# A change to a kernel

A Trainium2 kernel in Tile for eight cores. Each change is traced through the code before it is run; then its result is given, and at the end why.

## The inputs

From the reference program:

~~~python
D_MODEL = 1024
BATCH = 1
SEQ = 1024
DEPTH = 1
GRID_W = 64
CTX_LEN = 256
N_MIXERS = 3
NORM_EPS = 1e-6
MOD_CHUNKS = 6
SHORT_CONV_WIDTH = 4
SHORT_CONV_PAD = (2, 1)
LRU_WIDTH = 1280
LRU_BLOCKS = 10
LRU_BLOCK = LRU_WIDTH // LRU_BLOCKS
RG_C = 8.0
HGRN_HEAD_DIM = 128
HGRN_HEADS = D_MODEL // HGRN_HEAD_DIM
HGRN_CHUNK = 32
SSD_INNER = 2 * D_MODEL
SSD_HEAD_DIM = 64
SSD_HEADS = SSD_INNER // SSD_HEAD_DIM
SSD_GROUPS = 8
SSD_HPG = SSD_HEADS // SSD_GROUPS
SSD_STATE = 128
SSD_BC = SSD_GROUPS * SSD_STATE
SSD_CONV_DIM = SSD_INNER + 2 * SSD_BC
SSD_CHUNK = 64
FFN_HIDDEN = 2816
FFN_CONV = 3
kernel_name = 'hybrid_rglru_hgrn2_ssd_convffn_dit'
~~~

The reference program's inputs, by name, type and shape, before any split over the cores:

~~~text
x: bfloat16 [1, 1024, 1024]
c: bfloat16 [1, 1024]
ctx: bfloat16 [1, 256, 1024]
c_ctx: bfloat16 [1024]
mod_w: bfloat16 [1, 1024, 6144]
mod_b: bfloat16 [1, 6144]
ffn_w_up: bfloat16 [1, 1024, 5632]
ffn_conv_w: bfloat16 [1, 3, 3, 5632]
ffn_conv_b: bfloat16 [1, 5632]
ffn_w_down: bfloat16 [1, 2816, 1024]
lru_w_in: bfloat16 [1, 1024, 2560]
lru_conv_w: bfloat16 [1, 4, 1280]
lru_conv_b: bfloat16 [1, 1280]
lru_gate_w: bfloat16 [1, 2, 2, 10, 128, 128]
lru_gate_b: bfloat16 [1, 2, 2, 10, 128]
lru_lambda: bfloat16 [1, 2, 1280]
lru_w_out: bfloat16 [1, 1280, 1024]
hgrn_lb_logits: bfloat16 [1, 2, 1024]
hgrn_w_in: bfloat16 [0, 1024, 5120]
hgrn_norm_w: bfloat16 [0, 128]
hgrn_w_out: bfloat16 [0, 1024, 1024]
ssd_w_in: bfloat16 [0, 1024, 6208]
ssd_conv_w: bfloat16 [0, 4, 4096]
ssd_conv_b: bfloat16 [0, 4096]
ssd_dt_bias: bfloat16 [0, 2, 32]
ssd_a_log: bfloat16 [0, 2, 32]
ssd_d: bfloat16 [0, 32]
ssd_norm_w: bfloat16 [0, 2048]
ssd_w_out: bfloat16 [0, 2048, 1024]
final_norm_w: bfloat16 [1024]
~~~

## The kernel

This version passes the check below.

~~~python
import numpy as np
import ml_dtypes
from concourse import mybir
import concourse.bass as bass
from concourse.libnrt import PhysicalAddress, get_dma_mask_from_physical, logical_to_physical_core_id
BF = mybir.dt.bfloat16
F32 = mybir.dt.float32
A = mybir.ActivationFunctionType
O = mybir.AluOpType
G = [list(range(8))]
EPS = 1e-6
def input_shard_spec():
    ax = ("core_a", "core_b", "hbm")
    return {"x": (None, ax, None), "ctx": (None, ax, None)}
def _tables():
    t = np.zeros((128, 192), np.float32)
    t[:, :128] = np.eye(128)
    t[:, 128:160] = np.tile(np.eye(32), (4, 1))
    for dx in range(3):
        for par, rows in enumerate(((3, 0, None, 6), (0, None, 6, 3))):
            for pr, r in enumerate(rows):
                if r is not None:
                    t[r + dx, 160 + 13 * par + 3 * pr + dx] = 1.0
    t[9, 172] = 1.0
    t[9, 185] = 1.0
    return t.astype(ml_dtypes.bfloat16)
def kernel(tc, ins, outs):
    nc = tc.nc
    out = outs[0]
    V, S, P, T, SY = nc.vector, nc.scalar, nc.gpsimd, nc.tensor, nc.sync
    tab = nc.inline_tensor(_tables(), name="tab")
    gb_dram = nc.dram_tensor("gb_dram", [8, 32, 128], BF)
    m2_dram = nc.dram_tensor("m2_dram", [8, 1, 512], BF)
    per = tc.sbuf_pool(name="per", bufs=1)
    pool = per.__enter__()
    bigp = tc.sbuf_pool(name="bigp", bufs=1)
    bp = bigp.__enter__()
    def at(kb, shape, dt, name):
        return bp.tile(shape, dt, name=name, offset=int(kb * 1024))
    ident = pool.tile([128, 192], BF, name="ident")
    eye32 = ident[:, 128:160]
    r1 = pool.tile([16, 128], BF, name="r1")
    rmb = pool.tile([2, 128], BF, name="rmb")
    r2 = pool.tile([18, 128], BF, name="r2")
    mb2 = pool.tile([1, 512], BF, name="mb2")
    gw = pool.tile([128, 4, 128], BF, name="gw")
    gwb = pool.tile([128, 4, 32], BF, name="gwb")
    sel = pool.tile([128, 32], BF, name="sel")
    xown = pool.tile([128, 1024], BF, name="xown")
    frow = pool.tile([10, 704], BF, name="frow")
    mw1 = at(145.5, [128, 8, 256], BF, "mw1")
    mw2 = at(102, [128, 8, 512], BF, "mw2")
    wx = at(128, [128, 8, 256], BF, "wx")
    wy = at(132, [128, 8, 160], BF, "wy")
    wup = at(68, [128, 8, 704], BF, "wup")
    cown = at(157.5, [32, 1024], BF, "cown")
    ms = tc.manual_schedule()
    ms.__enter__()
    SY.dma_start(out=xown[:], in_=ins["x"][0, :, :])
    SY.dma_start(out=cown[:], in_=ins["ctx"][0, :, :])
    S.dma_start(out=r1[0:8, :], in_=ins["c"][0, :].rearrange("(k p) -> k p", p=128))
    S.dma_start(out=r1[8:16, :], in_=ins["c_ctx"][:].rearrange("(k p) -> k p", p=128))
    S.dma_start(out=ident[:], in_=tab[:, :])
    pid = SY.partition_id()
    ppid = P.partition_id()
    hq = pid // 4
    phq = ppid // 4
    warm = pool.tile([128, 1], F32, name="warm")
    V.memset(warm[:], 0.0)
    th = pool.tile([128, 16], F32, name="th")
    S.activation(out=th[:, 0:1], in_=warm[:], func=A.Tanh)
    spid = S.partition_id()
    P.dma_start(out=rmb[:], in_=ins["mod_b"][0, bass.ds(256 * ppid, 256)].rearrange("(k p) -> k p", p=128))
    SY.dma_start(out=mw1[:], in_=ins["mod_w"][0, :, bass.ds(256 * pid, 256)].rearrange("(k p) f -> p k f", p=128))
    wv = ins["lru_w_in"][0]
    S.dma_start(out=wx[:, :, 0:128], in_=wv[:, bass.ds(1280 + 128 * spid, 128)].rearrange("(k p) f -> p k f", p=128))
    SY.dma_start(out=wx[:, :, 128:256], in_=wv[:, bass.ds(2304 + 128 * hq, 128)].rearrange("(k p) f -> p k f", p=128))
    gbv = ins["lru_gate_b"][0].rearrange("d g k c -> (d g) (k c)")
    P.dma_start(out=r2[0:4, :], in_=ins["lru_conv_w"][0, :, bass.ds(128 * ppid, 128)])
    P.dma_start(out=r2[4:5, :], in_=ins["lru_conv_b"][0:1, bass.ds(128 * ppid, 128)])
    P.dma_start(out=r2[5:9, :], in_=gbv[:, bass.ds(128 * ppid, 128)])
    P.dma_start(out=r2[9:11, :], in_=ins["lru_lambda"][0, :, bass.ds(128 * ppid, 128)])
    SY.dma_start(out=r2[11:15, :], in_=ins["lru_conv_w"][0, :, bass.ds(1024 + 128 * hq, 128)])
    SY.dma_start(out=r2[15:16, :], in_=ins["lru_conv_b"][0:1, bass.ds(1024 + 128 * hq, 128)])
    gbv2 = ins["lru_gate_b"][0].rearrange("d g k c -> g d (k c)")
    SY.dma_start(
        out=r2[16:17, :].rearrange("o (g d c) -> o g d c", g=2, d=2),
        in_=gbv2[:, :, bass.ds(1024 + 32 * pid, 32)].unsqueeze(0),
    )
    for g in range(2):
        SY.dma_start(
            out=r2[17:18, 64 * g : 64 * g + 64].rearrange("o (d c) -> o d c", d=2),
            in_=ins["lru_lambda"][0:1, :, bass.ds(1024 + 32 * pid, 32)],
        )
    fv = ins["ffn_conv_w"][0].rearrange("a b (e f) -> (a b) e f", e=2)
    SY.dma_start(out=frow[0:9, :].rearrange("t (e f) -> t e f", e=2), in_=fv[:, :, bass.ds(352 * pid, 352)])
    fb = ins["ffn_conv_b"][0:1, :].rearrange("o (e f) -> o e f", e=2)
    SY.dma_start(out=frow[9:10, :].rearrange("t (e f) -> t e f", e=2), in_=fb[:, :, bass.ds(352 * pid, 352)])
    gwv = ins["lru_gate_w"][0].rearrange("d g k i j -> (d g) k i j")
    def mixer_loads():
        SY.dma_start(out=gw[:], in_=gwv[:, bass.ds(pid, 1), :, :].rearrange("e o i j -> i (e o) j"))
        SY.dma_start(
            out=gwb[:],
            in_=gwv[:, bass.ds(8 + hq, 1), :, bass.ds(32 * (pid % 4), 32)].rearrange("e o i j -> i (e o) j"),
        )
        SY.dma_start(out=sel[:], in_=tab[:, bass.ds(32 * (pid % 4), 32)])
        SY.dma_start(out=wy[:, :, 0:128], in_=wv[:, bass.ds(128 * pid, 128)].rearrange("(k p) f -> p k f", p=128))
        SY.dma_start(out=wy[:, :, 128:160], in_=wv[:, bass.ds(1024 + 32 * pid, 32)].rearrange("(k p) f -> p k f", p=128))
        SY.dma_start(out=mb2[:], in_=ins["mod_b"][0:1, bass.ds(2048 + 512 * pid, 512)])
        SY.dma_start(out=mw2[:], in_=ins["mod_w"][0, :, bass.ds(2048 + 512 * pid, 512)].rearrange("(k p) f -> p k f", p=128))
        for e in range(2):
            SY.dma_start(
                out=wup[:, :, 352 * e : 352 * e + 352],
                in_=ins["ffn_w_up"][0, :, bass.ds(2816 * e + 352 * pid, 352)].rearrange("(k p) f -> p k f", p=128),
            )
        SY.dma_start(out=wout[0][:], in_=ins["lru_w_out"][0, 0:640, :].rearrange("(k p) f -> p k f", p=128))
    wout = [at(92 + 10 * h, [128, 5, 1024], BF, f"wout{h}") for h in range(2)]
    with tc.psum_pool(name="ps1", bufs=1) as pp:
        def bank(name="pb", tag="pb"):
            return pp.tile([128, 512], F32, name=name, tag=tag, bufs=6 if tag == "pb" else 2)
        def bankbf():
            return pp.tile([128, 1024], BF, name="pbb", tag="pb", bufs=6)
        def heat(n_, rhs):
            pw_ = bank("heat")
            for _ in range(n_):
                T.matmul(pw_[:], lhsT=ident[:, 0:128], rhs=rhs, start=True, stop=True)
        ss = pool.tile([128, 2], F32, name="ss")
        V.memset(ss[:], 1.0)
        nhalf = pool.tile([128, 2], F32, name="nhalf")
        V.memset(nhalf[:], -0.5)
        quarter = pool.tile([128, 1], F32, name="quarter")
        V.memset(quarter[:], 0.25 * (1.0 + 2.0**-22))
        junk = at(159.5, [128, 1024], BF, "junk")
        junk2 = at(161.5, [32, 1024], BF, "junk2")
        S.activation(out=junk[:], in_=xown[:], func=A.Square, accum_out=ss[:, 0:1])
        c1 = pool.tile([128, 18], F32, name="c1")
        ps = bank()
        T.matmul(ps[:, 0:16], lhsT=r1[:], rhs=ident[0:16, 0:16], start=True, stop=True)
        T.matmul(ps[:, 16:18], lhsT=rmb[:], rhs=ident[0:2, 0:2], start=True, stop=True)
        V.tensor_copy(out=c1[:, 0:16], in_=ps[:, 0:16])
        S.activation(out=th[:], in_=c1[:, 0:16], func=A.Tanh, scale=0.5)
        V.tensor_tensor_reduce(out=junk2[:], in0=cown[:], in1=cown[:], scale=1.0, scalar=0.0, op0=O.mult, op1=O.add, accum_out=ss[0:32, 1:2])
        V.tensor_scalar(out=ss[:], in0=ss[:], scalar1=1.0 / 1024, scalar2=EPS, op0=O.mult, op1=O.add)
        P.tensor_tensor(out=ss[:], in0=ss[:], in1=nhalf[:], op=O.pow)
        V.tensor_scalar(out=th[:], in0=th[:], scalar1=0.5, scalar2=0.5, op0=O.mult, op1=O.add)
        sil = pool.tile([128, 2, 8], BF, name="sil")
        V.tensor_tensor(out=sil[:].rearrange("p v k -> p (v k)"), in0=th[:], in1=c1[:, 0:16], op=O.mult)
        V.tensor_copy(out=c1[:, 16:18], in_=ps[:, 16:18])
        psm = bank()
        for i in range(2):
            for k in range(8):
                T.matmul(psm[:, 2 * i : 2 * i + 2], lhsT=mw1[:, k, 128 * i : 128 * i + 128], rhs=sil[:, :, k], start=(k == 0), stop=(k == 7))
        xs = at(163.5, [128, 1024], BF, "xs")
        cs = at(165.5, [32, 1024], BF, "cs")
        V.tensor_scalar(out=xs[:], in0=xown[:], scalar1=ss[:, 0:1], scalar2=None, op0=O.mult)
        V.tensor_scalar(out=cs[:], in0=cown[:], scalar1=ss[0:32, 1:2], scalar2=None, op0=O.mult)
        md = pool.tile([128, 2, 2], F32, name="md")
        V.tensor_tensor(out=md[:], in0=psm[:, 0:4].rearrange("p (i v) -> p i v", v=2), in1=c1[:, 16:18].unsqueeze(2).to_broadcast([128, 2, 2]), op=O.add)
        xg = [at(167.5 + 1.25 * h, [128, 4, 160], BF, f"xg{h}") for h in range(2)]
        pts = [bankbf() for _ in range(2)]
        for h in range(2):
            for k in range(4):
                kk = 4 * h + k
                T.transpose(pts[h][:, 128 * k : 128 * k + 128], xs[:, 128 * kk : 128 * kk + 128], ident[:, 0:128])
            for k in range(4):
                kk = 4 * h + k
                T.transpose(pts[h][:, 512 + 32 * k : 544 + 32 * k], cs[:, 128 * kk : 128 * kk + 128], ident[0:32, 0:32])
            V.tensor_copy(out=xg[h][:, :, 0:128], in_=pts[h][:, 0:512].rearrange("p (k f) -> p k f", k=4))
            S.activation(out=xg[h][:, :, 128:160], in_=pts[h][:, 512:640].rearrange("p (k f) -> p k f", k=4), func=A.Identity)
        heat(7, xs[:, 0:512])
        mall = pool.tile([128, 8, 4], F32, name="mall")
        xall = [at(48 + 10 * h, [128, 8, 4, 160], BF, f"xall{h}") for h in range(2)]
        with tc.collective(replica_groups=G, shared_outs=[mall[:], xall[0][:], xall[1][:]], sems=3) as cc:
            n = [0, 0, 0]
            n[0] = cc.remote_dma_broadcast_einops(mall[:], md[:].rearrange("p i v -> p (i v)"), remote_sem=cc.sems[0], repeat="R p f -> S p R f")
            for h in range(2):
                n[1 + h] = cc.remote_dma_broadcast_einops(
                    xall[h][:].rearrange("p r k t -> p r (k t)"), xg[h][:].rearrange("p k t -> p (k t)"), remote_sem=cc.sems[1 + h], repeat="R p f -> S p R f"
                )
            cc.wait_inc(cc.sems[0], n[0], acquire=[mall[:]])
            for h in range(2):
                cc.wait_inc(cc.sems[1 + h], n[1 + h], acquire=[xall[h][:]])
        mv = mall[:].rearrange("p r (i v) -> p (r i) v", v=2)
        def xlat(k, r0, nr):
            return xall[k // 4][:, r0 : r0 + nr, k % 4, 0:128]
        def xctx(k):
            return xall[k // 4][:, :, k % 4, 128:160]
        V.tensor_copy(out=gw[0:1, 0, 0:1], in_=xg[1][0:1, 0, 0:1])
        mixer_loads()
        ps = bank()
        c2 = pool.tile([128, 18], F32, name="c2")
        T.matmul(ps[:, 0:18], lhsT=r2[:], rhs=ident[0:18, 0:18], start=True, stop=True)
        V.tensor_copy(out=c2[:], in_=ps[:, 0:18])
        lam = pool.tile([128, 3], F32, name="lam")
        lt = pool.tile([128, 3], F32, name="lt")
        nc4 = pool.tile([128, 3], F32, name="nc4")
        V.tensor_copy(out=lam[:, 0:2], in_=c2[:, 9:11])
        V.tensor_copy(out=lam[:, 2:3], in_=c2[:, 17:18])
        S.activation(out=lt[:], in_=lam[:], func=A.Abs)
        S.activation(out=lt[:], in_=lt[:], func=A.Exp, scale=-1.0)
        S.activation(out=lt[:], in_=lt[:], func=A.Ln, bias=1.0)
        S.activation(out=th[:, 0:1], in_=warm[:], func=A.Tanh)
        gbh = pool.tile([128, 5], F32, name="gbh")
        V.tensor_scalar(out=gbh[:, 0:4], in0=c2[:, 5:9], scalar1=0.5, scalar2=None, op0=O.mult)
        V.tensor_scalar(out=gbh[:, 4:5], in0=c2[:, 16:17], scalar1=0.5, scalar2=None, op0=O.mult)
        V.tensor_scalar(out=lam[:], in0=lam[:], scalar1=-1.0, scalar2=0.0, op0=O.mult, op1=O.max)
        sh = pool.tile([128, 8, 2], BF, name="sh")
        V.tensor_copy(out=sh[:], in_=mv[:, 0:8, :])
        sc1 = pool.tile([128, 8, 2], F32, name="sc1")
        V.tensor_scalar(out=sc1[:], in0=mv[:, 8:16, :], scalar1=1.0, scalar2=None, op0=O.add)
        wl = at(134.75, [128, 8, 416], BF, "wl")
        wc = at(141.5, [128, 8, 256], BF, "wc")
        for k in range(8):
            V.tensor_scalar(out=wl[:, k, 0:256], in0=wx[:, k, :], scalar1=sc1[:, k, 0:1], scalar2=None, op0=O.mult)
            V.tensor_scalar(out=wc[:, k, :], in0=wx[:, k, :], scalar1=sc1[:, k, 1:2], scalar2=None, op0=O.mult)
        cdiag = pool.tile([128, 8, 128], BF, name="cdiag")
        for w in range(2):
            for k in range(4):
                V.tensor_scalar(out=cdiag[:, 4 * w + k, :], in0=ident[:, 0:128], scalar1=c2[:, 11 * w + k : 11 * w + k + 1], scalar2=None, op0=O.mult)
        V.tensor_tensor(out=lt[:], in0=lt[:], in1=lam[:], op=O.add)
        V.tensor_scalar(out=nc4[:], in0=lt[:], scalar1=-4.0, scalar2=None, op0=O.mult)
        psb = bank()
        for w in range(2):
            for k in range(8):
                T.matmul(psb[:, 2 * w : 2 * w + 2], lhsT=wx[:, k, 128 * w : 128 * w + 128], rhs=sh[:, k, :], start=(k == 0), stop=(k == 7))
        bias = pool.tile([128, 8], F32, name="bias")
        V.tensor_copy(out=bias[:, 0:4], in_=psb[:, 0:4])
        PAIRS = [(0, 1), (2, 3), (4, 5), (6, 7), (8, 9), (10, 21), (11, 12), (13, 14), (15, 16), (17, 18), (19, 20)]
        fdg = at(79.25, [128, 11, 3, 4, 32], BF, "fdg")
        def build_fdg(b0, b1):
            for b in range(b0, b1):
                P.tensor_tensor(
                    out=fdg[:, b, :, :, :].rearrange("p x r c -> p r x c"),
                    in0=eye32.unsqueeze(1).unsqueeze(1).to_broadcast([128, 4, 3, 32]),
                    in1=fw[:, b, 0:12].rearrange("p (r x) -> p r x", x=3).unsqueeze(3).to_broadcast([128, 4, 3, 32]),
                    op=O.mult,
                )
        CH = [(0, 512, 2), (512, 512, 514), (1024, 256, 1029)]
        px = [[None] * 3, [None] * 3]
        def xproj(w, h, cis=(0, 1, 2)):
            for ci in cis:
                t0, n, b0 = CH[ci]
                if h == 0:
                    px[w][ci] = bank(tag="pq" if w and ci < 2 else "pb")
                for k in range(4 * h, 4 * h + 4):
                    if t0 == 1024:
                        lw, rh = wc[:, k, 128 * w : 128 * w + 128], xctx(k)
                    else:
                        lw, rh = wl[:, k, 128 * w : 128 * w + 128], xlat(k, t0 // 128, 4)
                    T.matmul(px[w][ci][:, 0:n], lhsT=lw, rhs=rh, start=(k == 0), stop=(k == 7))
                if h == 1:
                    c = 2 * w + (1 if t0 == 1024 else 0)
                    V.tensor_scalar(out=xbs[w][:, b0 : b0 + n], in0=px[w][ci][:, 0:n], scalar1=bias[:, c : c + 1], scalar2=None, op0=O.add)
        xbs, xc3s = [], []
        for w in range(2):
            xb = at(165.5 + 2.75 * w, [128, 1288], BF, f"xb{w}")
            P.memset(xb[:, 0:2], 0.0)
            P.memset(xb[:, 1026:1029], 0.0)
            P.memset(xb[:, 1285:1288], 0.0)
            xbs.append(xb)
            xc3s.append(at(171 + 3 * w, [128, 1280], BF, f"xc{w}"))
        def conv1(w, ci):
            cb = c2[:, 4:5] if w == 0 else c2[:, 15:16]
            t0, n, b0 = CH[ci]
            pc = bank()
            for k in range(4):
                T.matmul(pc[:, 0:n], lhsT=cdiag[:, 4 * w + k, :], rhs=xbs[w][:, b0 - 2 + k : b0 - 2 + k + n], start=(k == 0), stop=(k == 3))
            o = 0 if t0 == 1024 else 256 + t0
            V.tensor_scalar(out=xc3s[w][:, o : o + n], in0=pc[:, 0:n], scalar1=cb, scalar2=None, op0=O.add)
        trs = [at(32 + 5 * u, [128, 1280], F32, f"tr{u}") for u in range(3)]
        gxs = [at(149.5 + 2.5 * u, [128, 1280], BF, f"gx{u}") for u in range(3)]
        avs = [None, None, None]
        tis = [at(157.5 + 2.5 * u, [128, 1280], BF, f"ti{u}") for u in range(2)] + [at(162.5, [128, 1280], BF, "sq2u")]
        def expo(u):
            np_ = 64 if u == 2 else 128
            avs[u] = at(112 + 5 * u, [128, 1280], F32, f"av{u}")
            S.activation(out=avs[u][0:np_, :], in_=trs[u][0:np_, :], func=A.Exp, scale=nc4[0:np_, u : u + 1], bias=nc4[0:np_, u : u + 1])
            if u < 2:
                P.tensor_tensor(out=trs[u][:], in0=avs[u][:], in1=avs[u][:], op=O.mult)
            else:
                S.activation(out=trs[2][0:64, 0:640], in_=avs[2][0:64, 0:640], func=A.Square)
                P.tensor_tensor(out=trs[2][0:64, 640:1280], in0=avs[2][0:64, 640:1280], in1=avs[2][0:64, 640:1280], op=O.mult)
        def gateA(u, ci):
            t0, n, b0 = CH[ci]
            src = 0 if t0 == 1024 else 256 + t0
            o = src if u == 0 else t0
            rh = xc3s[0][:, src : src + n]
            pr = bank()
            pi = pr[:, 256:512] if n == 256 else bank()[:]
            T.matmul(pr[:, 0:n], lhsT=gw[:, 2 * u, :], rhs=rh, start=True, stop=True)
            T.matmul(pi[:, 0:n], lhsT=gw[:, 2 * u + 1, :], rhs=rh, start=True, stop=True)
            S.activation(out=trs[u][:, o : o + n], in_=pr[:, 0:n], func=A.Tanh, scale=0.5, bias=gbh[:, 2 * u : 2 * u + 1])
            S.activation(out=tis[u][:, o : o + n], in_=pi[:, 0:n], func=A.Tanh, scale=0.5, bias=gbh[:, 2 * u + 1 : 2 * u + 2])
        def gxA(u):
            if u == 0:
                V.scalar_tensor_tensor(out=gxs[0][:], in0=tis[0][:], scalar=1.0, in1=xc3s[0][:], op0=O.add, op1=O.mult)
            else:
                V.scalar_tensor_tensor(out=gxs[1][:, 0:1024], in0=tis[1][:, 0:1024], scalar=1.0, in1=xc3s[0][:, 256:1280], op0=O.add, op1=O.mult)
                V.scalar_tensor_tensor(out=gxs[1][:, 1024:1280], in0=tis[1][:, 1024:1280], scalar=1.0, in1=xc3s[0][:, 0:256], op0=O.add, op1=O.mult)
        BCH = [(0, 256, 0, 0), (256, 512, 256, 768), (768, 512, 768, 256)]
        def gateB(ci):
            n0, n, fs, bs = BCH[ci]
            xc = xc3s[1]
            fr, br = xc[:, fs : fs + n], xc[:, bs : bs + n][:, ::-1]
            pr = bank()
            psl = bank()
            for g in range(2):
                for d in range(2):
                    T.matmul(pr[64 * g + 32 * d : 64 * g + 32 * d + 32, 0:n], lhsT=gwb[:, 2 * d + g, :], rhs=(br if d else fr), start=True, stop=True, tile_position=(0, 64 * g + 32 * d))
            for d in range(2):
                T.matmul(psl[64 + 32 * d : 96 + 32 * d, 0:n], lhsT=sel[:], rhs=(br if d else fr), start=True, stop=True, tile_position=(0, 64 + 32 * d))
            S.activation(out=trs[2][:, n0 : n0 + n], in_=pr[:, 0:n], func=A.Tanh, scale=0.5, bias=gbh[:, 4:5])
            V.scalar_tensor_tensor(out=gxs[2][0:64, n0 : n0 + n], in0=trs[2][64:128, n0 : n0 + n], scalar=1.0, in1=psl[64:128, 0:n], op0=O.add, op1=O.mult)
        xproj(0, 0)
        xproj(1, 0, (2, 0))
        for k in range(8):
            P.tensor_scalar(out=wl[:, k, 256:416], in0=wy[:, k, :], scalar1=sc1[:, k, 0:1], scalar2=None, op0=O.mult)
        xproj(0, 1, (2, 0))
        conv1(0, 2)
        xproj(0, 1, (1,))
        gateA(0, 2)
        gateA(1, 2)
        xproj(1, 1, (2,))
        conv1(0, 0)
        conv1(0, 1)
        gateA(0, 0)
        gateA(0, 1)
        pcf = bank()
        for P_, bl in enumerate(PAIRS):
            for q in range(2):
                for r in range(2):
                    c0 = 64 * q + 32 * r
                    T.matmul(
                        pcf[c0 : c0 + 32, 13 * P_ : 13 * P_ + 13],
                        lhsT=frow[:, 32 * bl[q] : 32 * bl[q] + 32],
                        rhs=ident[0:10, 160 + 13 * r : 173 + 13 * r],
                        start=True,
                        stop=True,
                        tile_position=(0, c0),
                    )
        fw = pool.tile([128, 11, 13], BF, name="fw")
        V.tensor_copy(out=fw[:].rearrange("p b t -> p (b t)"), in_=pcf[:, 0:143])
        fcb = pool.tile([128, 6, 2], F32, name="fcb")
        b1 = pcf[:, 0:143].rearrange("p (b t) -> p b t", t=13)
        for q in range(2):
            V.tensor_copy(out=fcb[0:64, 0:6, q], in_=b1[64 * q : 64 * q + 64, 0:11:2, 12])
            V.tensor_copy(out=fcb[64:128, 0:5, q], in_=b1[64 * q : 64 * q + 64, 1:10:2, 12])
        V.tensor_copy(out=fcb[64:128, 5, 1:2], in_=b1[64:128, 5, 12:13])
        build_fdg(0, 4)
        expo(0)
        xproj(1, 1, (0,))
        gateA(1, 0)
        gateA(1, 1)
        gxA(0)
        xproj(1, 0, (1,))
        xproj(1, 1, (1,))
        expo(1)
        gxA(1)
        psr = bank()
        for k in range(8):
            T.matmul(psr[0:1, :], lhsT=sil[:, 0, k : k + 1], rhs=mw2[:, k, :], start=(k == 0), stop=(k == 7))
        md2 = pool.tile([1, 512], BF, name="md2")
        V.tensor_tensor(out=md2[:], in0=psr[0:1, :], in1=mb2[:], op=O.add)
        with tc.collective(replica_groups=G, shared_outs=[m2_dram[:, :, :]], sems=1) as cc:
            n = cc.remote_dma_broadcast_einops(m2_dram[:, :, :], md2[:], remote_sem=cc.sems[0], repeat="R p f -> S R p f")
            cc.wait_inc(cc.sems[0], n, acquire=[m2_dram[:, :, :]])
        m2 = m2_dram[:, :, :].rearrange("r o f -> (r o f)")
        gbc1 = at(145.5, [128, 1024], BF, "gbc1")
        gbc2 = at(147.5, [128, 256], BF, "gbc2")
        r3 = pool.tile([16, 128], BF, name="r3")
        SY.dma_start(out=wout[1][:], in_=ins["lru_w_out"][0, 640:1280, :].rearrange("(k p) f -> p k f", p=128))
        SY.dma_start(out=gbc1[:], in_=m2[0:1024].unsqueeze(0).to_broadcast([128, 1024]))
        SY.dma_start(out=r3[:], in_=m2[1024:3072].rearrange("(k p) -> k p", p=128))
        fnw = pool.tile([128, 256], BF, name="fnw")
        for c in range(4):
            SY.dma_start(out=gbc2[32 * c : 32 * c + 32, :], in_=m2[3072 + 256 * c : 3328 + 256 * c].unsqueeze(0).to_broadcast([32, 256]))
            SY.dma_start(out=fnw[32 * c : 32 * c + 32, :], in_=ins["final_norm_w"][256 * c : 256 * c + 256].unsqueeze(0).to_broadcast([32, 256]))
        for ci in (2, 0):
            conv1(1, ci)
        hs = [at(2.5 * u, [128, 1280], BF, f"hh{u}") for u in range(3)]
        gya = at(165.5, [128, 1024], BF, "gya")
        gyb = at(167.5, [32, 1024], BF, "gyb")
        hb2 = at(169.5, [32, 1024], BF, "hb2")
        gB = at(173.5, [32, 1024], BF, "gB")
        gA = at(171.5, [128, 1024], BF, "gA")
        fold = pool.tile([128, 4, 32], F32, name="fold")
        P.tensor_copy(out=fold[:], in_=eye32.unsqueeze(1).to_broadcast([128, 4, 32]))
        epsc = pool.tile([128, 1], F32, name="epsc")
        P.memset(epsc[:], EPS)
        S.activation(out=tis[0][0:128, :], in_=trs[0][0:128, :], func=A.Sqrt, scale=-0.25, bias=quarter[0:128, :])
        S.activation(out=tis[1][0:128, :], in_=trs[1][0:128, :], func=A.Sqrt, scale=-0.25, bias=quarter[0:128, :])
        V.tensor_tensor(out=gxs[0][:], in0=gxs[0][:], in1=tis[0][:], op=O.mult)
        conv1(1, 1)
        V.tensor_tensor_scan(out=hs[0][:], data0=avs[0][:], data1=gxs[0][:], initial=0.0, op0=O.mult, op1=O.add)
        P.tensor_tensor(out=gxs[1][:], in0=gxs[1][:], in1=tis[1][:], op=O.mult)
        for ci in range(3):
            gateB(ci)
        expo(2)
        psb2 = bank()
        for k in range(8):
            T.matmul(psb2[:, 0:2], lhsT=wy[:, k, 0:128], rhs=sh[:, k, :], start=(k == 0), stop=(k == 7))
        for k in range(8):
            T.matmul(psb2[0:32, 2:4], lhsT=wy[:, k, 128:160], rhs=sh[:, k, :], start=(k == 0), stop=(k == 7))
        pyb = bank()
        for k in range(8):
            for j in range(4):
                T.matmul(pyb[32 * j : 32 * j + 32, 0:256], lhsT=wl[:, k, 384:416], rhs=xlat(k, 2 * j, 2), start=(k == 0), stop=(k == 7), tile_position=(0, 32 * j))
        pya = []
        for t0 in (0, 512):
            py = bank(tag="pq")
            for k in range(8):
                T.matmul(py[:], lhsT=wl[:, k, 256:384], rhs=xlat(k, t0 // 128, 4), start=(k == 0), stop=(k == 7))
            pya.append(py)
        S.activation(out=tis[2][0:64, :], in_=trs[2][0:64, :], func=A.Sqrt, scale=-0.25, bias=quarter[0:64, :])
        V.tensor_tensor_scan(out=hs[1][:, ::-1], data0=avs[1][:, ::-1], data1=gxs[1][:, ::-1], initial=0.0, op0=O.mult, op1=O.add)
        P.tensor_tensor(out=gA[:], in0=hs[0][:, 256:1280], in1=hs[1][:, 0:1024], op=O.add)
        V.tensor_copy(out=bias[:, 4:6], in_=psb2[:, 0:2])
        for j in range(4):
            V.tensor_copy(out=bias[32 * j : 32 * j + 32, 6:7], in_=psb2[0:32, 2:3])
        V.tensor_tensor(out=gxs[2][0:64, :], in0=gxs[2][0:64, :], in1=tis[2][0:64, :], op=O.mult)
        V.tensor_tensor_scan(out=hs[2][0:64, :], data0=avs[2][0:64, :], data1=gxs[2][0:64, :], initial=0.0, op0=O.mult, op1=O.add)
        for e in range(2):
            S.activation(out=gya[:, 512 * e : 512 * e + 512], in_=pya[e][:], func=A.Gelu_apprx_tanh, bias=bias[:, 4:5])
        for j in range(4):
            S.activation(out=gyb[:, 256 * j : 256 * j + 256], in_=pyb[32 * j : 32 * j + 32, 0:256], func=A.Gelu_apprx_tanh, bias=bias[32 * j : 32 * j + 32, 6:7])
        V.tensor_tensor(out=gA[:], in0=gA[:], in1=gya[:], op=O.mult)
        for e in range(2):
            tt = slice(512 * e, 512 * e + 512)
            S.activation(out=hb2[:, tt], in_=hs[2][32:64, 256:1280][:, ::-1][:, tt], func=A.Identity)
            V.tensor_tensor(out=gB[:, tt], in0=hs[2][0:32, 256 + 512 * e : 768 + 512 * e], in1=hb2[:, tt], op=O.add)
            V.tensor_tensor(out=gB[:, tt], in0=gB[:, tt], in1=gyb[:, tt], op=O.mult)
        heat(12, hs[1][:, 0:512])
        build_fdg(4, 11)
        gall = at(136, [128, 2, 128], BF, "gall")
        gallA = at(138.5, [128, 8, 128], BF, "gallA")
        with tc.collective(replica_groups=G, shared_outs=[gallA[:], gb_dram[:, :, :]], sems=2) as cc:
            n0 = cc.remote_dma_broadcast_einops(gallA[:], gA[:].rearrange("c (s t) -> c s t", s=8), remote_sem=cc.sems[0], rearrange="R c S t -> S c R t")
            n1 = cc.remote_dma_broadcast_einops(gb_dram[:, :, :], gB[:].rearrange("c (s t) -> c s t", s=8), remote_sem=cc.sems[1], rearrange="R c S t -> S R c t")
            cc.wait_inc(cc.sems[0], n0, acquire=[gallA[:]])
            cc.wait_inc(cc.sems[1], n1, acquire=[gb_dram[:, :, :]])
        SY.dma_start(out=gall[:], in_=gb_dram[:, :, :].rearrange("(h q) c t -> (q c) h t", h=2))
        wd = [at(16 * g, [128, 8, 1024], BF, f"wd{g}") for g in range(3)]
        wdv = ins["ffn_w_down"][0].rearrange("(r c) f -> c r f", r=8)
        def loadwd(g, h, after):
            m = 128 if g < 2 else 96
            V.tensor_copy(out=wd[g][0:1, 4 * h, 0:1], in_=after)
            SY.dma_start(out=wd[g][0:m, 4 * h : 4 * h + 4, :], in_=wdv[128 * g : 128 * g + m, 4 * h : 4 * h + 4, :])
        pr3 = bank()
        T.matmul(pr3[:, 0:16], lhsT=r3[:], rhs=ident[0:16, 0:16], start=True, stop=True)
        m3 = pool.tile([128, 16], F32, name="m3")
        V.tensor_copy(out=m3[:, 0:8], in_=pr3[:, 0:8])
        V.tensor_scalar(out=m3[:, 8:16], in0=pr3[:, 8:16], scalar1=1.0, scalar2=None, op0=O.add)
        loadwd(0, 0, gallA[0:1, 0, 0:1])
        loadwd(0, 1, gallA[0:1, 0, 0:1])
        x1 = at(149.5, [128, 1024], F32, "x1")
        tmp = at(153.5, [128, 1024], F32, "tmp")
        junk3 = at(161.5, [128, 1024], BF, "junk3")
        sq2 = pool.tile([128, 4], F32, name="sq2")
        pos = [bank() for _ in range(2)]
        for part in (range(8), range(8, 10)):
            for hf in range(2):
                for i in part:
                    lt_ = gall[:, i - 8, :] if i >= 8 else gallA[:, i, :]
                    T.matmul(pos[hf][:], lhsT=lt_, rhs=wout[i // 5][:, i % 5, 512 * hf : 512 * hf + 512], start=(i == 0), stop=(i == 9))
        ub = at(48, [128, 11, 9, 66], BF, "ub")
        P.memset(ub[:, :, :, 0:1], 0.0)
        P.memset(ub[:, :, :, 65:66], 0.0)
        for q in range(2):
            P.memset(ub[64 * q : 64 * q + 32, :, 8, 1:65], 0.0)
            P.memset(ub[64 * q + 32 : 64 * q + 64, :, 0, 1:65], 0.0)
        S.activation(out=th[:, 0:1], in_=warm[:], func=A.Sqrt)
        sl = [slice(0, 512), slice(512, 1024)]
        for hf in range(2):
            V.tensor_tensor(out=tmp[:, sl[hf]], in0=pos[hf][:], in1=gbc1[:, sl[hf]], op=O.mult)
            (P if hf == 0 else V).tensor_tensor(out=x1[:, sl[hf]], in0=tmp[:, sl[hf]], in1=xown[:, sl[hf]], op=O.add)
            S.activation(out=junk3[:, sl[hf]], in_=x1[:, sl[hf]], func=A.Square, accum_out=sq2[:, hf : hf + 1])
        V.tensor_scalar(out=sq2[:, 2:3], in0=sq2[:, 0:1], scalar1=1.0 / 1024, scalar2=EPS, op0=O.mult, op1=O.add)
        S.activation(out=sq2[:, 3:4], in_=sq2[:, 1:2], func=A.Sqrt, scale=1.0 / 1024, bias=sq2[:, 2:3])
        V.reciprocal(out=sq2[:, 2:3], in_=sq2[:, 3:4])
        S.activation(out=th[:, 0:1], in_=warm[:], func=A.Silu)
        x1n = at(140.5, [128, 1024], BF, "x1n")
        h2 = [at(142.5 + 0.5 * j, [128, 2, 128], BF, f"h2{j}") for j in range(4)]
        h2all = [at(112 + 4 * j, [128, 8, 2, 128], BF, f"h2all{j}") for j in range(4)]
        for hf in range(2):
            V.tensor_scalar(out=x1n[:, sl[hf]], in0=x1[:, sl[hf]], scalar1=sq2[:, 2:3], scalar2=None, op0=O.mult)
        for hf in range(2):
            pt = bankbf()
            for k in range(4):
                kk = 4 * hf + k
                T.transpose(pt[:, 128 * k : 128 * k + 128], x1n[:, 128 * kk : 128 * kk + 128], ident[:, 0:128])
            for k in range(4):
                kk = 4 * hf + k
                if hf == 0:
                    V.tensor_scalar(out=h2[kk // 2][:, kk % 2, :], in0=pt[:, 128 * k : 128 * k + 128], scalar1=m3[:, 8 + kk : 9 + kk], scalar2=m3[:, kk : kk + 1], op0=O.mult, op1=O.add)
                else:
                    S.activation(out=h2[kk // 2][:, kk % 2, :], in_=pt[:, 128 * k : 128 * k + 128], func=A.Identity, scale=m3[:, 8 + kk : 9 + kk], bias=m3[:, kk : kk + 1])
        heat(9, x1n[:, 0:512])
        with tc.collective(replica_groups=G, shared_outs=[h_[:] for h_ in h2all], sems=4) as cc:
            n = [
                cc.remote_dma_broadcast_einops(
                    h2all[j][:].rearrange("p r k t -> p r (k t)"), h2[j][:].rearrange("p k t -> p (k t)"), remote_sem=cc.sems[j], repeat="R p f -> S p R f"
                )
                for j in range(4)
            ]
            for j in range(4):
                cc.wait_inc(cc.sems[j], n[j], acquire=[h2all[j][:]])
        for g in (1, 2):
            for h in range(2):
                loadwd(g, h, h2[3][0:1, 1, 0:1])
        x1h = pool.tile([128, 4, 256], F32, name="x1h")
        for s_ in range(4):
            for c in range(4):
                P.tensor_copy(out=x1h[32 * c : 32 * c + 32, s_, :], in_=x1[32 * s_ : 32 * s_ + 32, 256 * c : 256 * c + 256])
    with tc.psum_pool(name="ps2", bufs=1) as pp:
        NB = [4, 4, 3]
        def newpu():
            return pp.tile([128, 512], F32, name="pu", tag="pu", bufs=4)
        def upmm(pu, P_, ks):
            for k in ks:
                for q in range(2):
                    for r in range(2):
                        b = PAIRS[P_][q]
                        c0 = 64 * q + 32 * r
                        T.matmul(
                            pu[c0 : c0 + 32, :],
                            lhsT=wup[:, k, 32 * b : 32 * b + 32],
                            rhs=h2all[k // 2][:, :, k % 2, 64 * r : 64 * r + 64],
                            start=(k == 0),
                            stop=(k == 7),
                            tile_position=(0, c0),
                        )
        turn = [0]
        def upevict(pu, P_):
            act = turn[0] % 2 == 0
            turn[0] += 1
            for q in range(2):
                for r in range(2):
                    c0 = 64 * q + 32 * r
                    src = pu[c0 : c0 + 32, :].rearrange("p (g w) -> p g w", w=64)
                    dst = ub[c0 : c0 + 32, P_, r : r + 8, 1:65]
                    if act:
                        S.activation(out=dst, in_=src, func=A.Identity)
                    else:
                        V.tensor_copy(out=dst, in_=src)
        def up(P_):
            pu = newpu()
            upmm(pu, P_, range(8))
            upevict(pu, P_)
        CT = {
            (0, 0): [(0, 0, 0), (1, 0, 0), (0, 1, 1), (1, 1, 1)],
            (0, 1): [(0, 0, 2), (1, 0, 2), (0, 1, 3), (1, 1, 3)],
            (0, 2): [(0, 0, 4), (1, 0, 4), (0, 1, 5)],
            (1, 0): [(0, 0, 6), (1, 0, 6), (0, 1, 7), (1, 1, 7)],
            (1, 1): [(0, 0, 8), (1, 0, 8), (0, 1, 9), (1, 1, 9)],
            (1, 2): [(0, 0, 10), (1, 0, 10), (1, 1, 5)],
        }
        ga = [at(92 + 2 * g, [128, 2, 512], BF, f"ga{g}") for g in range(3)]
        gg = [at(98 + 2 * g, [128, 2, 512], BF, f"gg{g}") for g in range(3)]
        gr = [at(104 + 2 * g, [128, 8, 128], BF, f"gr{g}") for g in range(3)]
        def conv(e, g):
            pc = pp.tile([128, 2, 512], F32, name="pc", tag="pc", bufs=2)
            for it in range(6):
                ps_, dx = it % 2, it // 2
                for (q, p, P_) in CT[e, g]:
                    T.matmul(
                        pc[64 * p : 64 * p + 64, q, :],
                        lhsT=fdg[64 * q : 64 * q + 64, P_, dx, 2 * ps_ : 2 * ps_ + 2, :].rearrange("p r c -> p (r c)"),
                        rhs=ub[64 * q : 64 * q + 64, P_, ps_ : ps_ + 8, dx : dx + 64],
                        start=(it == 0),
                        stop=(it == 5),
                        tile_position=(64 * q, 64 * p),
                    )
            if e == 0:
                for q in range(2):
                    m = 64 if (g, q) == (2, 1) else 128
                    S.activation(out=ga[g][0:m, q, :], in_=pc[0:m, q, :], func=A.Silu, bias=fcb[0:m, g, q : q + 1])
                return
            for (p0, p1, q, qa) in [(0, 128, 0, 0), (0, 128, 1, 1)] if g < 2 else [(0, 64, 0, 0), (0, 64, 1, 1), (64, 128, 1, 0)]:
                V.scalar_tensor_tensor(
                    out=gg[g][p0:p1, qa, :], in0=pc[p0:p1, q, :], scalar=fcb[p0:p1, 3 + g, q : q + 1], in1=ga[g][p0:p1, qa, :], op0=O.add, op1=O.mult
                )
            with tc.collective(replica_groups=G, shared_outs=[gr[g][:]], sems=1) as cc:
                n = 0
                for b in range(NB[g]):
                    p, q = b // 2, b % 2
                    n += cc.remote_dma_broadcast_einops(
                        gr[g][32 * b : 32 * b + 32],
                        gg[g][64 * p : 64 * p + 64, q, :],
                        remote_sem=cc.sems[0],
                        rearrange="R (r c) (S x) -> S c R (r x)",
                        sizes={"r": 2, "S": 8},
                    )
                cc.wait_inc(cc.sems[0], n, acquire=[gr[g][:]])
        def down(s_, g):
            m = 32 * NB[g]
            for r in range(8):
                for c in range(4):
                    T.matmul(
                        pd[s_][32 * c : 32 * c + 32, 0:256],
                        lhsT=gr[g][0:m, r, 32 * s_ : 32 * s_ + 32],
                        rhs=wd[g][0:m, r, 256 * c : 256 * c + 256],
                        start=(g == 0 and r == 0),
                        stop=(g == 2 and r == 7),
                        tile_position=(0, 32 * c),
                    )
        ov = out[0].rearrange("(r s t) (c d) -> s c t r d", s=4, t=32, c=4)
        s4 = pool.tile([128, 12], F32, name="s4")
        x2s = [at(153.5 + s_, [128, 256], F32, f"x2{s_}") for s_ in range(4)]
        tms = [at(157.5 + s_, [128, 256], F32, f"tm{s_}") for s_ in range(4)]
        jk = at(161.5, [128, 256], BF, "jk")
        obs = [at(162 + 0.5 * s_, [128, 256], BF, f"ob{s_}") for s_ in range(4)]
        oalls = [at(166 + 4 * s_, [128, 8, 256], BF, f"oall{s_}") for s_ in range(4)]
        psum_ = [None] * 4
        for s_ in range(4):
            P.memset(oalls[s_][:], 0.0)
        def ep_x2(s_):
            V.tensor_tensor(out=tms[s_][:], in0=pd[s_][:, 0:256], in1=gbc2[:], op=O.mult)
            V.tensor_tensor(out=x2s[s_][:], in0=tms[s_][:], in1=x1h[:, s_, :], op=O.add)
            S.activation(out=jk[:], in_=x2s[s_][:], func=A.Square, accum_out=s4[:, s_ : s_ + 1])
        def ep_sum(s_):
            psum_[s_] = pp.tile([128, 2, 512], F32, name="pc", tag="pc", bufs=2)
            T.matmul(psum_[s_][:, 0, 0:1], lhsT=fold[:].rearrange("p r c -> p (r c)"), rhs=s4[:, s_ : s_ + 1], start=True, stop=True)
        def ep_rs(s_):
            S.activation(out=s4[:, 4 + s_ : 5 + s_], in_=psum_[s_][:, 0, 0:1], func=A.Sqrt, scale=1.0 / 1024, bias=epsc[:])
        def ep_out(s_):
            V.reciprocal(out=s4[:, 8 + s_ : 9 + s_], in_=s4[:, 4 + s_ : 5 + s_])
            V.scalar_tensor_tensor(out=obs[s_][:], in0=x2s[s_][:], scalar=s4[:, 8 + s_ : 9 + s_], in1=fnw[:], op0=O.mult, op1=O.mult)
        first = (0, 1, 6, 7, 2, 3)
        spare = pp.tile([128, 2, 512], F32, name="pc", tag="pc", bufs=2)
        pus = [newpu()[:] for _ in range(4)] + [spare[:, 0, :], spare[:, 1, :]]
        for j in range(3):
            for pu, P_ in zip(pus, first):
                upmm(pu, P_, (2 * j, 2 * j + 1))
        for pu, P_ in zip(pus, first):
            upmm(pu, P_, (6, 7))
            if P_ not in (2, 3):
                upevict(pu, P_)
        for pu, P_ in zip(pus[4:], first[4:]):
            upevict(pu, P_)
        conv(0, 0)
        up(8)
        up(9)
        conv(1, 0)
        up(4)
        up(5)
        conv(0, 1)
        up(10)
        conv(1, 1)
        pd = [pp.tile([128, 512], F32, name=f"pd{s_}", tag="pu", bufs=4) for s_ in range(4)]
        conv(0, 2)
        down(0, 0)
        down(1, 0)
        conv(1, 2)
        S.activation(out=th[:, 0:1], in_=warm[:], func=A.Sqrt)
        down(0, 1)
        down(1, 1)
        down(2, 0)
        down(2, 1)
        down(0, 2)
        ep_x2(0)
        down(1, 2)
        ep_x2(1)
        down(2, 2)
        ep_sum(0)
        ep_rs(0)
        ep_x2(2)
        ep_out(0)
        down(3, 0)
        down(3, 1)
        ep_sum(1)
        ep_rs(1)
        ep_out(1)
        down(3, 2)
        ep_sum(2)
        ep_rs(2)
        ep_x2(3)
        ep_out(2)
        ep_sum(3)
        ep_rs(3)
        ep_out(3)
        with tc.collective(replica_groups=G, shared_outs=[o_[:] for o_ in oalls], sems=4) as cc:
            for arm in tc.SwitchCoreId([mybir.EngineType.Pool]):
                rank, node = arm.logical % 8, arm.node_id_4
                def phys(lg):
                    return logical_to_physical_core_id(lg, node, trn_type="TRN2")
                base = arm.logical - rank
                to = phys(base)
                pa = PhysicalAddress.from_phys(to, node_id=node)
                mask = get_dma_mask_from_physical(phys(arm.logical), to)
                total = sum(bin(get_dma_mask_from_physical(phys(base + r), to)).count("1") for r in range(8))
                for s_ in range(4):
                    cc.remote_dma(oalls[s_][:, rank, :], obs[s_][:], remote_sem=cc.sems[s_], pid=pa.pnc, routing_id=pa.rid, dma_engine_mask=mask)
                if rank == 0:
                    for s_ in range(4):
                        cc.wait_inc(cc.sems[s_], total, acquire=[oalls[s_][:]])
        for s_ in range(4):
            for c in range(4):
                SY.dma_start(out=ov[s_, c], in_=oalls[s_][32 * c : 32 * c + 32, :, :])
    ms.__exit__(None, None, None)
    bigp.__exit__(None, None, None)
    per.__exit__(None, None, None)
~~~

## The check

Each version is built for the chip and then run in the instruction-level simulator with its race detector on. The run must end, and the outputs must be finite and agree with the reference within bounds. A version can fail by a data race, a semaphore race, a deadlock, NaN or inf, wrong values, a read of memory that it has not written, or a refusal by the build. The simulator fills memory that was never written with NaN and refuses most reads of bytes that still belong to an earlier tile. Tile gives a tile its slot at its first write; tiles of one tag take their slots in the order in which the code first writes them, while other ready work may be reordered; a deadlock over slots is found when the kernel is built.

## Change 1, to the kernel above

~~~diff
--- before.py
+++ after.py
@@ -275,11 +275,10 @@
             np_ = 64 if u == 2 else 128
             avs[u] = at(112 + 5 * u, [128, 1280], F32, f"av{u}")
             S.activation(out=avs[u][0:np_, :], in_=trs[u][0:np_, :], func=A.Exp, scale=nc4[0:np_, u : u + 1], bias=nc4[0:np_, u : u + 1])
-            if u < 2:
-                P.tensor_tensor(out=trs[u][:], in0=avs[u][:], in1=avs[u][:], op=O.mult)
-            else:
-                S.activation(out=trs[2][0:64, 0:640], in_=avs[2][0:64, 0:640], func=A.Square)
-                P.tensor_tensor(out=trs[2][0:64, 640:1280], in0=avs[2][0:64, 640:1280], in1=avs[2][0:64, 640:1280], op=O.mult)
+            m = (0, 448, 640)[u]
+            if m:
+                S.activation(out=trs[u][0:np_, 0:m], in_=avs[u][0:np_, 0:m], func=A.Square)
+            P.tensor_tensor(out=trs[u][0:np_, m:], in0=avs[u][0:np_, m:], in1=avs[u][0:np_, m:], op=O.mult)
         def gateA(u, ci):
             t0, n, b0 = CH[ci]
             src = 0 if t0 == 1024 else 256 + t0
@@ -325,28 +324,6 @@
         conv1(0, 1)
         gateA(0, 0)
         gateA(0, 1)
-        pcf = bank()
-        for P_, bl in enumerate(PAIRS):
-            for q in range(2):
-                for r in range(2):
-                    c0 = 64 * q + 32 * r
-                    T.matmul(
-                        pcf[c0 : c0 + 32, 13 * P_ : 13 * P_ + 13],
-                        lhsT=frow[:, 32 * bl[q] : 32 * bl[q] + 32],
-                        rhs=ident[0:10, 160 + 13 * r : 173 + 13 * r],
-                        start=True,
-                        stop=True,
-                        tile_position=(0, c0),
-                    )
-        fw = pool.tile([128, 11, 13], BF, name="fw")
-        V.tensor_copy(out=fw[:].rearrange("p b t -> p (b t)"), in_=pcf[:, 0:143])
-        fcb = pool.tile([128, 6, 2], F32, name="fcb")
-        b1 = pcf[:, 0:143].rearrange("p (b t) -> p b t", t=13)
-        for q in range(2):
-            V.tensor_copy(out=fcb[0:64, 0:6, q], in_=b1[64 * q : 64 * q + 64, 0:11:2, 12])
-            V.tensor_copy(out=fcb[64:128, 0:5, q], in_=b1[64 * q : 64 * q + 64, 1:10:2, 12])
-        V.tensor_copy(out=fcb[64:128, 5, 1:2], in_=b1[64:128, 5, 12:13])
-        build_fdg(0, 4)
         expo(0)
         xproj(1, 1, (0,))
         gateA(1, 0)
@@ -375,12 +352,11 @@
         for c in range(4):
             SY.dma_start(out=gbc2[32 * c : 32 * c + 32, :], in_=m2[3072 + 256 * c : 3328 + 256 * c].unsqueeze(0).to_broadcast([32, 256]))
             SY.dma_start(out=fnw[32 * c : 32 * c + 32, :], in_=ins["final_norm_w"][256 * c : 256 * c + 256].unsqueeze(0).to_broadcast([32, 256]))
-        for ci in (2, 0):
+        for ci in (2, 0, 1):
             conv1(1, ci)
         hs = [at(2.5 * u, [128, 1280], BF, f"hh{u}") for u in range(3)]
         gya = at(165.5, [128, 1024], BF, "gya")
         gyb = at(167.5, [32, 1024], BF, "gyb")
-        hb2 = at(169.5, [32, 1024], BF, "hb2")
         gB = at(173.5, [32, 1024], BF, "gB")
         gA = at(171.5, [128, 1024], BF, "gA")
         fold = pool.tile([128, 4, 32], F32, name="fold")
@@ -390,7 +366,6 @@
         S.activation(out=tis[0][0:128, :], in_=trs[0][0:128, :], func=A.Sqrt, scale=-0.25, bias=quarter[0:128, :])
         S.activation(out=tis[1][0:128, :], in_=trs[1][0:128, :], func=A.Sqrt, scale=-0.25, bias=quarter[0:128, :])
         V.tensor_tensor(out=gxs[0][:], in0=gxs[0][:], in1=tis[0][:], op=O.mult)
-        conv1(1, 1)
         V.tensor_tensor_scan(out=hs[0][:], data0=avs[0][:], data1=gxs[0][:], initial=0.0, op0=O.mult, op1=O.add)
         P.tensor_tensor(out=gxs[1][:], in0=gxs[1][:], in1=tis[1][:], op=O.mult)
         for ci in range(3):
@@ -411,26 +386,53 @@
             for k in range(8):
                 T.matmul(py[:], lhsT=wl[:, k, 256:384], rhs=xlat(k, t0 // 128, 4), start=(k == 0), stop=(k == 7))
             pya.append(py)
-        S.activation(out=tis[2][0:64, :], in_=trs[2][0:64, :], func=A.Sqrt, scale=-0.25, bias=quarter[0:64, :])
+        hv = [slice(0, 640), slice(640, 1280)]
+        for e in range(2):
+            S.activation(out=tis[2][0:64, hv[e]], in_=trs[2][0:64, hv[e]], func=A.Sqrt, scale=-0.25, bias=quarter[0:64, :])
         V.tensor_tensor_scan(out=hs[1][:, ::-1], data0=avs[1][:, ::-1], data1=gxs[1][:, ::-1], initial=0.0, op0=O.mult, op1=O.add)
         P.tensor_tensor(out=gA[:], in0=hs[0][:, 256:1280], in1=hs[1][:, 0:1024], op=O.add)
         V.tensor_copy(out=bias[:, 4:6], in_=psb2[:, 0:2])
         for j in range(4):
             V.tensor_copy(out=bias[32 * j : 32 * j + 32, 6:7], in_=psb2[0:32, 2:3])
-        V.tensor_tensor(out=gxs[2][0:64, :], in0=gxs[2][0:64, :], in1=tis[2][0:64, :], op=O.mult)
-        V.tensor_tensor_scan(out=hs[2][0:64, :], data0=avs[2][0:64, :], data1=gxs[2][0:64, :], initial=0.0, op0=O.mult, op1=O.add)
+        for e in range(2):
+            V.tensor_tensor(out=gxs[2][0:64, hv[e]], in0=gxs[2][0:64, hv[e]], in1=tis[2][0:64, hv[e]], op=O.mult)
+            V.tensor_tensor_scan(
+                out=hs[2][0:64, hv[e]], data0=avs[2][0:64, hv[e]], data1=gxs[2][0:64, hv[e]], initial=hs[2][0:64, 639:640] if e else 0.0, op0=O.mult, op1=O.add
+            )
         for e in range(2):
             S.activation(out=gya[:, 512 * e : 512 * e + 512], in_=pya[e][:], func=A.Gelu_apprx_tanh, bias=bias[:, 4:5])
         for j in range(4):
             S.activation(out=gyb[:, 256 * j : 256 * j + 256], in_=pyb[32 * j : 32 * j + 32, 0:256], func=A.Gelu_apprx_tanh, bias=bias[32 * j : 32 * j + 32, 6:7])
         V.tensor_tensor(out=gA[:], in0=gA[:], in1=gya[:], op=O.mult)
+        psg = [bank() for _ in range(2)]
         for e in range(2):
             tt = slice(512 * e, 512 * e + 512)
-            S.activation(out=hb2[:, tt], in_=hs[2][32:64, 256:1280][:, ::-1][:, tt], func=A.Identity)
-            V.tensor_tensor(out=gB[:, tt], in0=hs[2][0:32, 256 + 512 * e : 768 + 512 * e], in1=hb2[:, tt], op=O.add)
-            V.tensor_tensor(out=gB[:, tt], in0=gB[:, tt], in1=gyb[:, tt], op=O.mult)
-        heat(12, hs[1][:, 0:512])
-        build_fdg(4, 11)
+            T.matmul(psg[e][0:32, :], lhsT=ident[0:32, 0:32], rhs=hs[2][0:32, 256 + 512 * e : 768 + 512 * e], start=True, stop=False, tile_position=(0, 0))
+            T.matmul(psg[e][0:32, :], lhsT=ident[32:64, 32:64], rhs=hs[2][32:64, 256:1280][:, ::-1][:, tt], start=False, stop=True, tile_position=(32, 0))
+            V.tensor_tensor(out=gB[:, tt], in0=psg[e][0:32, :], in1=gyb[:, tt], op=O.mult)
+        pcf = bank()
+        for P_, bl in enumerate(PAIRS):
+            for q in range(2):
+                for r in range(2):
+                    c0 = 64 * q + 32 * r
+                    T.matmul(
+                        pcf[c0 : c0 + 32, 13 * P_ : 13 * P_ + 13],
+                        lhsT=frow[:, 32 * bl[q] : 32 * bl[q] + 32],
+                        rhs=ident[0:10, 160 + 13 * r : 173 + 13 * r],
+                        start=True,
+                        stop=True,
+                        tile_position=(0, c0),
+                    )
+        fw = pool.tile([128, 11, 13], BF, name="fw")
+        V.tensor_copy(out=fw[:].rearrange("p b t -> p (b t)"), in_=pcf[:, 0:143])
+        fcb = pool.tile([128, 6, 2], F32, name="fcb")
+        b1 = pcf[:, 0:143].rearrange("p (b t) -> p b t", t=13)
+        for q in range(2):
+            V.tensor_copy(out=fcb[0:64, 0:6, q], in_=b1[64 * q : 64 * q + 64, 0:11:2, 12])
+            V.tensor_copy(out=fcb[64:128, 0:5, q], in_=b1[64 * q : 64 * q + 64, 1:10:2, 12])
+        V.tensor_copy(out=fcb[64:128, 5, 1:2], in_=b1[64:128, 5, 12:13])
+        heat(16, hs[1][:, 0:512])
+        build_fdg(0, 11)
         gall = at(136, [128, 2, 128], BF, "gall")
         gallA = at(138.5, [128, 8, 128], BF, "gallA")
         with tc.collective(replica_groups=G, shared_outs=[gallA[:], gb_dram[:, :, :]], sems=2) as cc:
~~~

### Trace

1. The hunks, in the diff's order.
 - `expo`: Square of `trs[u]` is now split between ScalarE (columns 0:m) and GpSimd (m:), with m = 0, 448, 640.
 - The `pcf`/`fw`/`fcb` block and `build_fdg(0, 4)` leave the place before `expo(0)`.
 - `conv1(1, 1)` joins `for ci in (2, 0, 1)`. Tile `hb2` goes.
 - The Sqrt of `tis[2]` splits at column 640, as do the `gxs[2]` product and the `hs[2]` scan; the second scan starts from `hs[2][0:64, 639:640]`.
 - The add of the two `hs[2]` halves moves to TensorE: new `psg`, two banks of tag `pb`, with two matmuls each.
 - The `pcf` block comes back after it, then `heat(16, ...)` and `build_fdg(0, 11)`.

2. `expo`. For u=0, m=0: no activation, and GpSimd does all 1280 columns of 128 partitions, as before. For u=1, ScalarE writes `trs[1][0:128, 0:448]` and GpSimd writes 448:1280. For u=2, the split at 640 over 64 partitions is the old one. Do the two engines overlap? The column ranges are disjoint and `avs[u]` is only read by both. The later Sqrt reads the whole of `trs[1]`, and Tile's dependencies cover both writers. All operands are SBUF, so GpSimd is allowed. This closes.

3. The `pcf` move. Who reads `fw` and `fcb` before their new place? `build_fdg` reads `fw`, and its only remaining call, `build_fdg(0, 11)`, follows the `fw` copy. `fcb` is read only in `conv(e, g)`, in the second PSUM pool. All 11 pairs are built by one call, so `fdg[:, 0:4]` still has a writer. `fdg` takes 11*3*4*32*2 = 8448 bytes from 79.25 KiB, ending at 87.5; `wup` ends at 79 and `wout` starts at 92. Its later first write displaces nothing. The removed copies carried ordering only for their own tiles.

4. `conv1(1, 1)` earlier. It reads `xbs[1]` columns 512:1027, written by `xproj(1, 1, (0,))`, by `xproj(1, 1, (1,))` and, in the pad, by the memset at 1026:1029. The convolution's input is columns b0-2+k to b0-2+k+n with b0=514: from 512 at k=0 to 1027 at k=3. All were issued earlier. Output goes to `xc3s[1][:, 768:1280]`, read only by `gateB`. `gyb` at 167.5 overlaps `xb1` (168.25 on), but it is written after the convolution. No loss.

5. The split scan. First trip: columns 0:640, initial 0.0. Second: 640:1280, initial `hs[2][0:64, 639:640]`, a bf16 [64, 1] value just written by VectorE. Is a same-engine read-after-write ordered? The Trainium skill's VectorE page says the DRAIN does not make it safe without a semaphore, and Tile tracks that dependency on `hs[2]`. A bf16 scalar operand is read at its own dtype by that page. The carry is rounded to bf16 once, a small error against bf16 outputs. The recurrence itself is unchanged, and `gxs[2]` half e is formed before its scan. This closes for values.

6. Space in tag `pb`. Before `psg` come six `gateB` banks, then `psb2` and `pyb`. With six slots, `psg[0]` and `psg[1]` follow `pyb`, then `pcf`, `heat`, `pr3`. Each reused slot's readers (the Tanh activations, the `gxs[2]` products, the bias copies, the Gelu of `pyb`) are issued without needing a later bank. `psg[0]` needs a `gateB` slot whose readers precede it. No cycle appears.

7. The `psg` matmuls, operand by operand. The first is
 `T.matmul(psg[e][0:32, :], lhsT=ident[0:32, 0:32], ... start=True, stop=False, tile_position=(0, 0))`
 and the second
 `T.matmul(psg[e][0:32, :], lhsT=ident[32:64, 32:64], rhs=hs[2][32:64, 256:1280][:, ::-1][:, tt], start=False, stop=True, tile_position=(32, 0))`.
 `ident[32:64, 32:64]` is the 32x32 identity block. Operands start at partitions 0 and 32, matching their row positions. Output is 512 fp32, one bank, quadrant 0. For e=0 the first rhs is columns 256:768; the reversed slice begins at 1279 and ends at 768. For e=1 they are 768:1280 and 767 down to 256. This is the sum that `hb2` gave, so values would be right if the two writes were ordered.

8. Are those two writes ordered? Both are TensorE instructions, both write all 512 columns of one bank on partitions 0-31, and they use different row tiles, 0 and 32. Both read the same finished `hs[2]`, so no wait falls between them. The Trainium skill's PSUM page says different row tiles may not access one bank at the same time and that software must keep them apart; it measures the same bank and quadrant as a collision, error 1004 at four or more columns per matmul. Its TensorE page says that tiles on distinct row groups run concurrently, starting about 4 ns apart, while N=512 takes hundreds of nanoseconds. In-order completion of matmuls does not separate their writes in time.

9. Does Tile insert a wait? Two TensorE instructions on one bank get queue order only, and that is not enough across row tiles. The accumulation through `start=False` adds no semaphore. For comparison, `conv` places `(64 * q, 64 * p)` outputs at `pc[..., q, :]`, so row tile 0 and row tile 64 write different banks; `gateB` and `pyb` stay on row 0. The new pair is the kernel's only case of two row tiles in one bank. It arises for e=0 and again for e=1.

10. The remaining places. VectorE's product takes one PSUM input `psg[e]` and `gyb` from SBUF, legal. `heat(16, hs[1][:, 0:512])` reads a finished `hs[1]`. Nothing else in the diff conflicts.

11. Weighing. Steps 2 to 6 close. Steps 8 and 9 leave two unordered PSUM writes from different row tiles in one bank and quadrant, with back-to-back issue on every schedule. The forecast is a PSUM bank conflict reported as a data race; if the detector did not model row tiles, the values would come out right.

Verdict before the run: it fails with a data race (chance of passing: 17 in 100).

### Result

The version failed with a data race.

~~~text
concourse.bass_interp.WorkerRaceCondition: Worker process crashed during simulation: 1 (exit code 1), 3 (exit code 1), 6 (exit code 1), 8 (exit code 1)
Worker 1 raised bass_rust.PsumBankConflict: PSUM bank conflict (core 0): PE WRITE(pb_658) and the earlier PE WRITE(pb_658) both use PSUM bank 2, partitions 0-31, and nothing orders them: the earlier instruction is PE instruction #466 and engine PE is only synchronized with PE instructions through #368. PSUM collision: two Tensor Engine matmuls from different row tiles (stationary operands at SBUF partitions 0 and 32, tiling mode 32x32) write the same PSUM bank quadrant (partitions 0-31 and 0-31) without ordering. The PE array runs different row tiles of one tiling mode concurrently; on trn2 th [cut]
Prior Instruction I-660 :  PE Matmult wait:S[DVE_88]>=82 out=[dt.float32@pb_658_set:[[512, 32], [1, 512]]] in=[dt.bfloat16@hh2_522_set+256:[[1280, 32], [1, 512]], dt.bfloat16@ident_100_set:[[192, 32], [1, 32]]] start_tensor_calc=True stop_tensor_calc=False tile_size=(32, 32) tile_position=(0, 0) ldweights=False  layer=timed_kernel
Current Instruction I-661 :  PE Matmult out=[dt.float32@pb_658_set:[[512, 32], [1, 512]]] in=[dt.bfloat16@hh2_522_set+42239:[[1280, 32], [-1, 512]], dt.bfloat16@ident_100_set+6176:[[192, 32], [1, 32]]] start_tensor_calc=False stop_tensor_calc=True tile_size=(32, 32) tile_position=(32, 0) ldweights=False  update:S[PE_88]+=2 layer=timed_kernel
Prior Instruction Traceback:
File "kernel.py", line 410, in kernel
T.matmul(psg[e][0:32, :], lhsT=ident[0:32, 0:32], rhs=hs[2][0:32, 256 + 512 * e : 768 + 512 * e], start=True, stop=False, tile_position=(0, 0))
~~~

## Trying a fix

Steps 8 and 9 found this fault. I-660 and I-661 are the `psg[0]` pair, with stationary operands at partitions 0 and 32; both write `pb_658`, bank 2, partitions 0-31. The later one waits for PE only through #368, the earlier is #466. Both need one row tile.

~~~diff
--- before.py
+++ after.py
@@ -408,6 +408,6 @@
         for e in range(2):
             tt = slice(512 * e, 512 * e + 512)
-            T.matmul(psg[e][0:32, :], lhsT=ident[0:32, 0:32], rhs=hs[2][0:32, 256 + 512 * e : 768 + 512 * e], start=True, stop=False, tile_position=(0, 0))
-            T.matmul(psg[e][0:32, :], lhsT=ident[32:64, 32:64], rhs=hs[2][32:64, 256:1280][:, ::-1][:, tt], start=False, stop=True, tile_position=(32, 0))
+            T.matmul(psg[e][0:32, :], lhsT=ident[0:64, 0:32], rhs=hs[2][0:64, 256 + 512 * e : 768 + 512 * e], start=True, stop=False, tile_position=(0, 0))
+            T.matmul(psg[e][0:32, :], lhsT=ident[0:64, 32:64], rhs=hs[2][0:64, 256:1280][:, ::-1][:, tt], start=False, stop=True, tile_position=(0, 0))
             V.tensor_tensor(out=gB[:, tt], in0=psg[e][0:32, :], in1=gyb[:, tt], op=O.mult)
         pcf = bank()
~~~

Both matmuls now contract partitions 0-63 from row position 0, so queue order suffices. `ident[0:64, 0:32]` is zero on rows 32-63 and `ident[0:64, 32:64]` on rows 0-31; the unwanted half of `hs[2]`, written and finite, adds zero. Banks and accumulation flags stay. The new risk is the tile shape of 64 rows by 32 columns, used nowhere else here, besides a later fault that the stop hid. Both look small. Chance of passing: 88 in 100.

The patched version passed the check.

The run confirms that the pair may share the bank once both matmuls use one row tile; the patched version was not run on a chip. The patch cures the fault for `e=0` and `e=1` and gives up only the overlap of two row tiles. No other place needs mending. "Both need one row tile" is too strong: a wait between the two writes would order them too. The 64-by-32 shape was accepted.

## Why change 1 failed

The rule is on the Trainium skill's PSUM page: TensorE writes from different row tiles of one tiling mode into one bank and quadrant must be ordered by software, and queue order is too weak for that. `start=False` sets accumulation, not order. Before the change ScalarE copied one half into `hb2` and VectorE added the other, so no PSUM bank was involved.

On a chip this pair would raise error 1004, which that page measured at four or more fp32 columns per matmul; here there are 512.

The trace in hindsight. The forecast was right. Steps 7 to 9 hold and decided it.

Step 1's "Square of `trs[u]`" is loose: the square is of `avs[u]`, written to `trs[u]`. Step 6 reaches the right end: six `pb` tiles back from `psg[0]` is the third of the six `gateB` banks, and from `psg[1]` the fourth. The bias copies and the Gelu of `pyb`, also listed there, matter for the later tiles `pr3` and `pos[0]`.

The first result settles step 11's doubt: the detector models row tiles. The patched version keeps the split `expo` and scan and the moved `pcf` and `conv1(1, 1)`, and it passed, so the closures of steps 2 to 6 stand in the simulator.

To carry over. When a change adds matmuls on partial rows, accumulating or not, compare the stationary operands' start partitions for each PSUM bank and quadrant: writes from two different row tiles of one tiling mode into one need a wait or an explicit drain between them, since TensorE queue order and `start=False` do not order them. Zero rows in a taller stationary operand can put both on one row tile instead.
